# A change to a kernel

A Trainium2 kernel in Tile for eight cores. Each change is traced through the code before it is run; then its result is given, and at the end why.

## The inputs

From the reference program:

~~~python
D_MODEL = 1024
BATCH = 1
SEQ = 1024
DEPTH = 1
GRID_W = 64
N_ATT_HEADS = 8
ATT_HEAD_DIM = 64
D_ATT = N_ATT_HEADS * ATT_HEAD_DIM
WIN_H_MAX = 8
WIN_W = 16
Q_BLOCK_W = 16
KV_BLOCK_W = Q_BLOCK_W + WIN_W
N_COL_BLOCKS = GRID_W // Q_BLOCK_W
D_REC = D_MODEL
N_REC_BLOCKS = 16
REC_BLOCK = D_REC // N_REC_BLOCKS
CONV_W = 4
LRU_C = 8.0
N_DIR = 2
D_FF = 4 * D_MODEL
EPS = 1e-6
D_IN = 3 * D_ATT + 2 * D_REC + 2 * D_MODEL
SPLITS = [int(v) for v in np.cumsum([D_ATT, D_ATT, D_ATT, D_REC, D_REC, D_MODEL])]
kernel_name = "hybrid_natten_rglru_gated_encoder"
_drawn_inputs = setup_float32
def setup_float32(seed: int = 0) -> dict:
    key = jax.random.key(0)
    ks = jax.random.split(key, 20)
    f32 = jnp.float32
    nrm = lambda k, shape, fan_in: jax.random.normal(k, shape, f32) * (fan_in ** -0.5)
    x = jax.random.normal(ks[0], (BATCH, SEQ, D_MODEL), f32)
    ln1_g = 1.0 + 0.05 * jax.random.normal(ks[1], (DEPTH, D_MODEL), f32)
    w_in = nrm(ks[2], (DEPTH, D_MODEL, D_IN), D_MODEL)
    b_in = 0.02 * jax.random.normal(ks[3], (DEPTH, D_IN), f32)
    rpb = 0.02 * jax.random.normal(ks[4], (DEPTH, N_ATT_HEADS, 2 * WIN_H_MAX - 1, 2 * WIN_W - 1), f32)
    w_att_o = nrm(ks[5], (DEPTH, D_ATT, D_MODEL), D_ATT)
    conv_w = nrm(ks[6], (DEPTH, CONV_W, D_REC), CONV_W)
    conv_b = 0.02 * jax.random.normal(ks[7], (DEPTH, D_REC), f32)
    w_rg_a = nrm(ks[8], (DEPTH, N_DIR, N_REC_BLOCKS, REC_BLOCK, REC_BLOCK), REC_BLOCK)
    b_rg_a = 0.02 * jax.random.normal(ks[9], (DEPTH, N_DIR, D_REC), f32)
    w_rg_i = nrm(ks[10], (DEPTH, N_DIR, N_REC_BLOCKS, REC_BLOCK, REC_BLOCK), REC_BLOCK)
    b_rg_i = 0.02 * jax.random.normal(ks[11], (DEPTH, N_DIR, D_REC), f32)
    a_c = jax.random.uniform(ks[12], (DEPTH, N_DIR, D_REC), f32, 0.9, 0.999)
    a0 = a_c ** (1.0 / LRU_C)
    lru_lambda = jnp.log(a0) - jnp.log1p(-a0)
    w_rec_o = nrm(ks[13], (DEPTH, D_REC, D_MODEL), D_REC)
    w_out = nrm(ks[14], (DEPTH, D_MODEL, D_MODEL), D_MODEL)
    ln2_g = 1.0 + 0.05 * jax.random.normal(ks[15], (DEPTH, D_MODEL), f32)
    w_ff1 = nrm(ks[16], (DEPTH, D_MODEL, D_FF), D_MODEL)
    w_ff2 = nrm(ks[17], (DEPTH, D_FF, D_MODEL), D_FF)
    lnf_g = 1.0 + 0.05 * jax.random.normal(ks[18], (D_MODEL,), f32)
    return {"x": x, "ln1_g": ln1_g, "w_in": w_in, "b_in": b_in, "rpb": rpb,
            "w_att_o": w_att_o, "conv_w": conv_w, "conv_b": conv_b,
            "w_rg_a": w_rg_a, "b_rg_a": b_rg_a, "w_rg_i": w_rg_i, "b_rg_i": b_rg_i,
            "lru_lambda": lru_lambda, "w_rec_o": w_rec_o, "w_out": w_out,
            "ln2_g": ln2_g, "w_ff1": w_ff1, "w_ff2": w_ff2, "lnf_g": lnf_g}
def setup_float32(seed=0):
    import zlib
    import numpy as np
    out = dict(_drawn_inputs(seed))
    spreads = {}
    factors = {'rpb': 37.053, 'b_rg_a': 34.065, 'b_rg_i': 25.203}
    for name, (base, spread) in spreads.items():
        noise = np.random.default_rng([zlib.crc32(name.encode()), seed]).standard_normal(out[name].shape)
        drawn = base * np.exp(spread * noise) if base else spread * noise
        out[name] = __import__('jax').numpy.asarray(drawn.astype(out[name].dtype))
    for name, factor in factors.items():
        out[name] = (out[name] * factor).astype(out[name].dtype)
    return out
def setup_inputs():
    return {k: jnp.asarray(v).astype(jnp.bfloat16) for k, v in setup_float32(0).items()}
~~~

## The kernel

This version passes the check below. Lines that stand in the diff are not repeated here, as marked.

~~~python
import concourse.bass as bass
from concourse import mybir
from concourse.masks import make_identity
from concourse.replica_groups import get_cc_xor_peer_info
BF = mybir.dt.bfloat16
F32 = mybir.dt.float32
AF = mybir.ActivationFunctionType
OP = mybir.AluOpType
AX = mybir.AxisListType
C8 = ("core_a", "core_b", "hbm")
EPS = 1e-6
NEG = -1e30
def input_shard_spec():
    return {
        "x": (None, C8, None),
        "rpb": (None, C8, None, None),
        "conv_w": (None, None, C8),
        "conv_b": (None, C8),
        "w_rg_a": (None, None, C8, None, None),
        "b_rg_a": (None, None, C8),
        "w_rg_i": (None, None, C8, None, None),
        "b_rg_i": (None, None, C8),
        "lru_lambda": (None, None, C8),
        "w_ff1": (None, None, "hbm"),
        "w_ff2": (None, "hbm", None),
    }
def kernel(tc, ins, outs):
    nc = tc.nc
    G = [list(range(8))]
    V, S, T, P = nc.vector, nc.scalar, nc.tensor, nc.gpsimd
    import contextlib
    es = contextlib.ExitStack()
    with es:
        es.enter_context(tc.manual_schedule())
        wp = es.enter_context(tc.sbuf_pool(name="wp", bufs=1))
        wm = es.enter_context(tc.sbuf_pool(name="wm", bufs=1))
        keep = es.enter_context(tc.sbuf_pool(name="keep", bufs=1))
        psum = es.enter_context(tc.psum_pool(name="psum", bufs=4))
        dram = es.enter_context(tc.tile_pool(name="dram", bufs=1, space=bass.MemoryType.DRAM))
        ph1 = tc.sbuf_pool(name="ph1", bufs=1)
        p1 = ph1.__enter__()
        def bank(name):
            return psum.tile([128, 512], F32, tag="bank", name=name)
        def scbank(name):
            return psum.tile([128, 512], F32, tag="sc", bufs=4, name=name)
        def after(inst, other):
# ... lines 47 to 53 stand in the diff
        xs = keep.tile([128, 1024], BF, name="xs")
        ident = keep.tile([128, 128], BF, name="ident")
        ident2 = keep.tile([128, 128], BF, name="ident2")
        cols = keep.tile([128, 48], F32, name="cols")
        halfc = keep.tile([128, 48], F32, name="halfc")
        ssq = keep.tile([128, 8], F32, name="ssq")
        epst = keep.tile([128, 1], F32, name="epst")
        quart = keep.tile([128, 1], F32, name="quart")
        bq8 = keep.tile([128, 1], F32, name="bq8")
        sp = keep.tile([128, 4, 2], F32, name="sp")
        n4 = keep.tile([128, 2], F32, name="n4")
        sm = keep.tile([128, 8, 4], F32, name="sm")
        fin = keep.tile([128, 8], F32, name="fin")
        pair = keep.tile([128, 128], F32, name="pair")
        rows1 = p1.tile([8, 128], BF, name="rows1")
        rows = p1.tile([48, 128], BF, name="rows")
        diagr = p1.tile([128, 128], BF, name="diagr")
        junk = p1.tile([128, 1024], BF, name="junk")
        zero = p1.tile([128, 512], BF, name="zero")
# ... lines 73 to 82 stand in the diff
        qT = p1.tile([64, 1024], BF, name="qT")
        kT = p1.tile([64, 1024], BF, name="kT")
# ... lines 85 to 91 stand in the diff
        wu = p1.tile([128, 1024], F32, name="wu")
        uc = p1.tile([128, 1024], BF, name="uc")
        gy = p1.tile([128, 1024], BF, name="gy")
        rec = p1.tile([128, 1024], BF, name="rec")
        wi = [p1.tile([128, 8, 128], BF, name=f"wi{s}") for s in range(4)]
        hT = [p1.tile([128, 8, 256], BF, name=f"hT{j}") for j in range(4)]
        gt = [junk, p1.tile([128, 1024], BF, name="gt1")]
        watt = wm.tile([128, 4, 1024], BF, name="watt", offset=0)
        wrec = wm.tile([128, 8, 1024], BF, name="wrec", offset=8192)
        wout = wm.tile([128, 8, 1024], BF, name="wout", offset=24576)
        w1 = [wp.tile([128, 8, 512], BF, name=f"w1_{m}") for m in range(4)]
        tb = dram.tile([4, 16, 15, 32], BF, name="tb")
        neg = rec[0:64, 0:480]
        V.memset(neg, NEG)
        V.memset(epst[:], EPS)
        V.memset(rows[:], 0.0)
        V.memset(zero[:], 0.0)
        V.memset(quart[:], 0.25)
        V.memset(upad[:, 0:2], 0.0)
        V.memset(upad[:, 1026:1028], 0.0)
        nc.scalar.dma_start(out=xs[:], in_=ins["x"][0])
        nc.scalar.dma_start(out=rows1[:], in_=ins["ln1_g"][0].rearrange("(a c) -> a c", c=128))
        pid = nc.sync.partition_id()
        make_identity(nc, ident[:])
        S.activation(fin[:, 0:1], epst[:], AF.Sqrt)
        w_in = ins["w_in"][0].rearrange("(k p) c -> p k c", p=128)
        w_big = w_in[:, :, 1536:5632].rearrange("p k (s c) -> p k s c", s=4)
        w_qkv = w_in[:, :, 0:1536].rearrange("p k (s c) -> p k s c", s=3)
        b_in = ins["b_in"]
        bqkv = b_in[:, 0:1536].rearrange("o (s c) -> o s c", s=3)
        nc.sync.dma_start(out=wi[0][:], in_=w_big[:, :, 0, bass.ds(pid * 128, 128)])
# ... lines 123 to 129 stand in the diff
        nc.gpsimd.dma_start(out=rows[24:32, :], in_=ins["ln2_g"][0].rearrange("(a c) -> a c", c=128))
        nc.gpsimd.dma_start(out=rows[5:9, :], in_=ins["conv_w"][0])
        nc.gpsimd.dma_start(out=rows[9:10, :], in_=ins["conv_b"][:])
        nc.gpsimd.dma_start(out=rows[10:12, :], in_=ins["b_rg_a"][0])
        nc.gpsimd.dma_start(out=rows[12:14, :], in_=ins["b_rg_i"][0])
        tap = tb[:]
        rp = ins["rpb"][0, 0]
        def tbap(off, dims):
            return bass.AP(tensor=tap.tensor, offset=tap.offset + off, ap=dims)
        def rpap(off, dims):
            return bass.AP(tensor=rp.tensor, offset=rp.offset + off, ap=dims)
        CS, NS = 480, 7680
        for n in (1, 2):
            nc.sync.dma_start(out=tbap(n * NS, [[CS + 1, 16], [32, 15], [1, 16]]),
                              in_=rpap(7, [[0, 16], [31, 15], [1, 16]]))
        nc.sync.dma_start(out=tbap(0, [[32, 15], [CS, 8], [1, 16]]),
                          in_=rpap(15, [[31, 15], [-1, 8], [1, 16]]))
        nc.sync.dma_start(out=tbap(8 * CS, [[CS + 1, 8], [32, 15], [1, 16]]),
                          in_=rpap(7, [[0, 8], [31, 15], [1, 16]]))
        nc.sync.dma_start(out=tbap(3 * NS + 8, [[CS + 1, 8], [32, 15], [1, 16]]),
# ... lines 150 to 156 stand in the diff
        V.scalar_tensor_tensor(hown[:, 4:8, :].rearrange("p a b -> p (a b)"), xs[:, 512:1024], 1.0, xs[:, 512:1024],
# ... lines 158 to 164 stand in the diff
        V.tensor_copy(cols[:, 16:24], pst1[:])
        ccm = tc.collective(
            replica_groups=G, sems=8,
# ... lines 168 to 174 stand in the diff
                            cols[:, 16 + 2 * j:18 + 2 * j].unsqueeze(2).broadcast_to([128, 2, 128]), OP.mult)
            inc = cc.remote_dma_broadcast_einops(
                hT[j][:], hown[:, 2 * j:2 * j + 2, :].rearrange("p k f -> p (k f)"),
                remote_sem=cc.sems[j], repeat="R p f -> S p R f")
        gathered = cc.last_trigger
        P.memset(wg[:], 0.0)
        for b in range(2):
            for gi, nm in enumerate(("w_rg_a", "w_rg_i")):
                nc.gpsimd.dma_start(
                    out=wg[b * 64:(b + 1) * 64, 2 * gi:2 * gi + 2, b * 64:(b + 1) * 64],
                    in_=ins[nm][0][:, b].rearrange("d c e -> c d e"),
                )
        V.memset(bias_[0][:], NEG)
        V.memset(bias_[1][:], NEG)
        def bload(h):
            for rl in range(8):
# ... lines 191 to 201 stand in the diff
        V.tensor_scalar(halfc[:, 0:16], cols[:, 0:16], 0.5, None, OP.mult)
        V.tensor_scalar(bq8[:], cols[:, 0:1], 0.125, None, OP.mult)
        lam = cols[:, 14:16]
        V.tensor_scalar(sp[:, 0], lam, -1.0, 0.0, OP.mult, OP.max)
        V.scalar_tensor_tensor(sp[:, 1], lam, -1.0, lam, OP.mult, OP.min)
        for j in range(4):
            V.tensor_scalar(diag[:, j, :], ident[:], cols[:, 5 + j:6 + j], None, OP.mult)
        S.activation(sp[:, 1], sp[:, 1], AF.Exp)
        S.activation(sp[:, 2], sp[:, 1], AF.Ln, bias=1.0)
# ... lines 211 to 229 stand in the diff
            return T.matmul(ps[:].rearrange("p (a b) -> p a b", a=4), w,
                            hT[j][:, 4 * n:4 * n + 4, kk * 128:(kk + 1) * 128],
                            start=(j == 0 and kk == 0), stop=(j == 3 and kk == 1))
        Ms = [lambda k: wi[0][:, k, :], lambda k: wqk[:, k].rearrange("p s c -> p (s c)")]
        zps = [[bank(f"z{m}{n}") for n in range(2)] for m in range(2)]
        for j in range(4):
            for m in range(2):
                for n in range(2):
                    for kk in range(2):
                        zmm(zps[m][n], Ms[m](2 * j + kk), j, n, kk)
        stream = []
        def ld(out, in_, extra=None):
            d = nc.sync.dma_start(out=out, in_=in_)
            if len(stream) >= 4:
                after(d, stream[-4])
            if extra is not None:
                after(d, extra)
            stream.append(d)
# ... lines 248 to 254 stand in the diff
                ld(t[:, k], v[:, k])
        v1 = ins["w_ff1"][0].rearrange("(k p) c -> p k c", p=128)
        for m in range(4):
            for kq in range(4):
                ld(w1[m][:, 2 * kq:2 * kq + 2], v1[:, 2 * kq:2 * kq + 2, m * 512:(m + 1) * 512])
        for n in range(2):
            V.tensor_scalar(upad[:, 2 + n * 512:2 + (n + 1) * 512], zps[0][n][:], cols[:, 1:2], None, OP.add)
        for n in range(2):
            sl = slice(n * 512, (n + 1) * 512)
            S.activation(qT[:, sl].rearrange("p (m r c) -> p r m c", m=4, r=8)[:, ::-1],
                         zps[1][n][0:64, :].rearrange("p (r m c) -> p r m c", r=8, m=4), AF.Identity, bias=bq8[0:64], scale=0.125)
            S.activation(kT[:, sl], zps[1][n][64:128, :], AF.Identity, bias=cols[64:128, 0:1])
        for n in range(2):
            cb = bank(f"cv{n}")
# ... lines 269 to 281 stand in the diff
            h, n = divmod(i, 4)
            sc[i] = scbank(f"sc{i}")
            c0 = cstart[n]
# ... lines 285 to 290 stand in the diff
        def norm(i):
# ... lines 292 to 317 stand in the diff
                zmm(ps, w[:, k, :], k // 2, n, k % 2)
            return ps
        def square(d):
# ... lines 321 to 421 stand in the diff
        cc.wait_inc(cc.sems[5], i5, acquire=[attR[:]])
        ccm.__exit__(None, None, None)
        ph1.__exit__(None, None, None)
        p2 = es.enter_context(tc.sbuf_pool(name="p2", bufs=1, reuse_waits="tile"))
        w2 = [p2.tile([128, 4, 1024], BF, name=f"w2_{g}") for g in range(4)]
        lnf = p2.tile([128, 512], BF, name="lnf")
        attK = p2.tile([128, 4, 128], BF, name="attK")
        mix = p2.tile([128, 8, 128], BF, name="mix")
        t1 = [p2.tile([128, 256], F32, name=f"t1{g}") for g in range(4)]
        t2 = [p2.tile([128, 256], F32, name=f"t2{g}") for g in range(2)]
        x2 = p2.tile([128, 2, 512], F32, name="x2")
        x2b = p2.tile([128, 2, 512], BF, name="x2b")
        x2T = p2.tile([128, 8, 128], BF, name="x2T")
        junk2 = p2.tile([128, 512], BF, name="junk2")
        act = p2.tile([128, 16, 128], BF, name="act")
        actp = p2.tile([128, 16, 128], BF, name="actp")
        x2Tp = p2.tile([128, 8, 128], BF, name="x2Tp")
        pps = p2.tile([128, 2, 512], BF, name="pps")
        ppr = p2.tile([128, 2, 512], BF, name="ppr")
        allo = p2.tile([128, 2, 8, 512], BF, name="allo")
        y = [p2.tile([128, 512], F32, name=f"y{h}") for h in range(2)]
        yl = [p2.tile([128, 512], F32, name=f"yl{h}") for h in range(2)]
        ob = [p2.tile([128, 512], BF, name=f"ob{h}") for h in range(2)]
        c2m = tc.collective(replica_groups=G, shared_outs=[allo[:], x2Tp[:], ppr[:]], sems=5)
        c2 = c2m.__enter__()
        def swap(dst, src, sem):
            for arm in tc.SwitchCoreId([mybir.EngineType.Pool], n=128):
                peer = get_cc_xor_peer_info(arm.logical, 1, node_id_4=arm.node_id_4)
                back = get_cc_xor_peer_info(arm.logical ^ 1, 1, node_id_4=arm.node_id_4)
                c2.remote_dma(dst, src, remote_sem=sem, pid=peer.peer_pid,
                              routing_id=peer.peer_routing_id, dma_engine_mask=peer.peer_dma_mask)
                c2.wait_inc(sem, bin(back.peer_dma_mask).count("1"), acquire=[dst])
        rls = [p2.tile([128, 512], BF, name=f"rl{i}") for i in range(2)]
        v2 = ins["w_ff2"][0].rearrange("(k p) c -> p k c", p=128)
        for g in range(4):
            for k in range(4):
# ... lines 458 to 464 stand in the diff
                T.matmul(ps[n * 64:(n + 1) * 64, :], lhsT[:, h * 64:(h + 1) * 64], rhs[:, n * 512:(n + 1) * 512],
                         start=start, stop=stop, tile_position=(0, n * 64))
        for h in range(2):
            halves(po[h], ident2[:], xs[:], h, True, False)
        for g in range(4):
            yr = bank(f"yr{g}")
            for m in (2 * g, 2 * g + 1):
                for k in range(8):
                    T.matmul(yr[:, (m % 2) * 128:(m % 2 + 1) * 128], wrec[:, k, m * 128:(m + 1) * 128], recR[:, k, :],
                             start=(k == 0), stop=(k == 7))
# ... lines 475 to 482 stand in the diff
                for k in range(4):
                    T.matmul(ya[:, (m % 2) * 128:(m % 2 + 1) * 128], watt[:, k, m * 128:(m + 1) * 128], attK[:, k, :],
                             start=(k == 0), stop=(k == 3))
            V.scalar_tensor_tensor(t2[g % 2][:], gaR[:, 2 * g:2 * g + 2].rearrange("p a b -> p (a b)"), 1.0,
                                   ya[:, 0:256], OP.add, OP.mult)
            V.tensor_tensor(mix[:, 2 * g:2 * g + 2].rearrange("p a b -> p (a b)"), t1[g][:], t2[g % 2][:], OP.add)
        for ks in (range(0, 6), range(6, 8)):
            for h in range(2):
                for k in ks:
                    halves(po[h], mix[:, k, :], wout[:, k, :], h, False, k == 7)
        x2Tv = x2T[:].rearrange("p (n c) (h t) -> p c n h t", n=2, h=2)
        lnv = cols[:, 24:32].rearrange("p (n c) -> p c n", n=2)
        for cp in range(2):
            for h in range(2):
                S.activation(x2b[:, h, cp * 256:(cp + 1) * 256], po[h][:, cp * 256:(cp + 1) * 256], AF.Copy, scale=0.5)
                px = psum.tile([128, 2, 128], BF, tag="sc", bufs=4, name=f"px{cp}{h}")
                for t in range(2):
                    T.transpose(px[:, t, :], x2b[:, h, (2 * cp + t) * 128:(2 * cp + t + 1) * 128], ident[:])
                V.tensor_tensor(x2Tv[:, 2 * cp:2 * cp + 2, :, h, :], px[:].rearrange("p c (n t) -> p c n t", n=2),
                                lnv[:, 2 * cp:2 * cp + 2].unsqueeze(3).broadcast_to([128, 2, 2, 64]), OP.mult)
        swap(x2Tp[:], x2T[:], c2.sems[2])
        for h in range(2):
            V.tensor_scalar(x2[:, h], po[h][:], 0.5, None, OP.mult)
            S.activation(junk2[:], x2[:, h], AF.Square, accum_out=ssq[:, 3 + h:4 + h])
        korder = (0, 1, 4, 5, 2, 3, 6, 7)
        for who, (xt, at) in enumerate(((x2T, act), (x2Tp, actp))):
            for mg in range(4):
                fb = bank(f"f{who}{mg}")
                for mi in range(4):
                    for k in korder:
                        T.matmul(fb[:, mi * 128:(mi + 1) * 128], w1[mg][:, k, mi * 128:(mi + 1) * 128], xt[:, k, :],
                                 start=(k == korder[0]), stop=(k == korder[-1]))
                rl_ = rls[mg % 2]
                S.activation(rl_[:], fb[:], AF.Relu)
                V.tensor_tensor(at[:, 4 * mg:4 * mg + 4].rearrange("p a b -> p (a b)"), rl_[:], rl_[:], OP.mult)
                if who == 0 and mg == 1:
                    psq = scbank("psq")
                    T.matmul(psq[:, 0:2], pair[:], ssq[:, 3:5], start=True, stop=True)
                    V.tensor_scalar(fin[:, 4:6], psq[:, 0:2], 1.0 / 1024, EPS, OP.mult, OP.add)
                    V.reciprocal(fin[:, 6:8], fin[:, 4:6])
        for h in range(2):
            pp = bank(f"pp{h}")
            for k in range(16):
                halves(pp, actp[:, k, :], w2[k // 4][:, k % 4, :], h, k == 0, k == 15)
            S.copy(pps[:, h], pp[:])
            swap(ppr[:, h], pps[:, h], c2.sems[3 + h])
        def finish(h):
            psf = scbank(f"psf{h}")
            T.matmul(psf[:, 0:1], pair[:], ssq[:, 6 + h:7 + h], start=True, stop=True)
            S.activation(fin[:, h:h + 1], psf[:, 0:1], AF.Sqrt, scale=1.0 / 1024, bias=epst[:])
            V.reciprocal(fin[:, 2 + h:3 + h], fin[:, h:h + 1])
            S.activation(ob[h][:, 0:192], yl[h][:, 0:192], AF.Copy, scale=fin[:, 2 + h:3 + h])
            V.tensor_scalar(ob[h][:, 192:512], yl[h][:, 192:512], fin[:, 2 + h:3 + h], None, OP.mult)
            for arm in tc.SwitchCoreId([mybir.EngineType.Pool], n=128):
                r = arm.logical % 8
                if r == 0:
                    total = 0
                    for q in range(1, 8):
                        peer = get_cc_xor_peer_info(arm.logical + q, q, node_id_4=arm.node_id_4)
                        total += bin(peer.peer_dma_mask).count("1")
                    c2.wait_inc(c2.sems[h], total, acquire=[allo[:, h]])
                else:
                    peer = get_cc_xor_peer_info(arm.logical, r, node_id_4=arm.node_id_4)
                    c2.remote_dma(allo[:, h, r], ob[h][:], remote_sem=c2.sems[h], pid=peer.peer_pid,
                                  routing_id=peer.peer_routing_id, dma_engine_mask=peer.peer_dma_mask)
            orow = outs[0][0].rearrange("(r h t) (n c) -> h n t r c", r=8, h=2, n=2)[h]
            with tc.If(pid == 0):
                for n in range(2):
                    nc.sync.dma_start(out=orow[n][:, 0], in_=ob[h][n * 64:(n + 1) * 64, :])
                for n in range(2):
                    nc.sync.dma_start(out=orow[n][:, 1:8], in_=allo[n * 64:(n + 1) * 64, h, 1:8])
        S.activation(fin[:, 0:1], epst[:], AF.Sqrt)
        for h in range(2):
            pf = bank(f"pf{h}")
            V.scalar_tensor_tensor(x2[:, h], ppr[:, h], fin[:, 6 + h:7 + h], x2[:, h], OP.mult, OP.add)
            for k in range(16):
                halves(pf, act[:, k, :], w2[k // 4][:, k % 4, :], h, k == 0, k == 15)
                if h == 1 and k == 9:
                    finish(0)
            V.scalar_tensor_tensor(y[h][:], pf[:], fin[:, 6 + h:7 + h], x2[:, h], OP.mult, OP.add)
            S.activation(junk2[:], y[h][:], AF.Square, accum_out=ssq[:, 6 + h:7 + h])
            V.tensor_tensor(yl[h][:], y[h][:], lnf[:], OP.mult)
        finish(1)
        c2m.__exit__(None, None, None)
~~~

## The check

Each version is built for the chip and then run in the instruction-level simulator with its race detector on. The run must end, and the outputs must be finite and agree with the reference within bounds. A version can fail by a data race, a semaphore race, a deadlock, NaN or inf, wrong values, a read of memory that it has not written, or a refusal by the build. The simulator fills memory that was never written with NaN and refuses most reads of bytes that still belong to an earlier tile. Tile gives a tile its slot at its first write; tiles of one tag take their slots in the order in which the code first writes them, while other ready work may be reordered; a deadlock over slots is found when the kernel is built. The race detector takes semaphore waits and drains, with what follows from them, as order. Queue order serves between TensorE's matmuls and transposes, except in the row-tile case below; on another engine it does not order a compute instruction's write after an earlier compute instruction's read, whatever the distance. It also counts as data races, when nothing orders them, two engines on one PSUM bank and 32-partition quadrant, reads included; two matmuls from different row tiles of one tiling mode into one bank and quadrant; and two Pool instructions in which different Q7 cores both read or both write the same 16 partitions, the cores being counted from each operand's start partition. A wait on an engine's compute instruction covers its earlier compute instructions. Most reads of SBUF or PSUM bytes last written under another tensor's name are refused, padding included.

## Change 1, to the kernel above

~~~diff
--- before.py
+++ after.py
@@ -47,7 +47,7 @@
             tc.add_manual_dep(inst.ins, other.ins.name,
                               mybir.DependencyInfo(mybir.DependencyClass.Sync, mybir.DependencyReason.DATA),
                               reason="weight load pacing")
-        attR = keep.tile([64, 8, 128], BF, name="attR")
+        attR = keep.tile([128, 8, 64], BF, name="attR")
         recR = keep.tile([128, 8, 128], BF, name="recR")
         gaR = keep.tile([128, 8, 128], BF, name="gaR")
         grR = keep.tile([128, 8, 128], BF, name="grR")
@@ -73,10 +73,10 @@
         hown = p1.tile([128, 8, 128], BF, name="hown")
         diag = p1.tile([128, 4, 128], BF, name="diag")
         wg = p1.tile([128, 4, 128], BF, name="wg")
-        sel = p1.tile([128, 4, 2, 128], BF, name="sel")
         wqk = p1.tile([128, 8, 2, 64], BF, name="wqk")
         wv = p1.tile([128, 8, 64], BF, name="wv")
-        vnat = p1.tile([128, 8, 64], BF, name="vnat")
+        vTs = p1.tile([128, 512], BF, name="vTs")
+        wp2 = p1.tile([128, 1024], F32, name="wp2")
         upad = p1.tile([128, 1028], BF, name="upad")
         bias_ = [p1.tile([128, 1552], BF, name=f"bias{h}") for h in range(2)]
         bias = [b[:, 0:1536].rearrange("p (n k) -> p n k", n=4) for b in bias_]
@@ -85,7 +85,7 @@
         vsb = p1.tile([128, 4, 4, 64], BF, name="vsb")
         prs = [p1.tile([128, 384], BF, name=f"pr{i}") for i in range(4)] + [bias_[0][:, i * 384:(i + 1) * 384] for i in range(4)]
         pTs = [p1.tile([128, 3, 128], BF, name=f"pT{i}") for i in range(4)]
-        attT = p1.tile([64, 1024], BF, name="attT")
+        attT = p1.tile([128, 512], BF, name="attT")
         ta = [p1.tile([128, 1024], F32, name=f"ta{d}") for d in range(2)]
         ti = [p1.tile([128, 1024], BF, name=f"ti{d}") for d in range(2)]
         a2 = [p1.tile([128, 1024], F32, name=f"a2{d}") for d in range(2)]
@@ -123,7 +123,8 @@
         nc.gpsimd.dma_start(out=tb[:].rearrange("n c d k -> (n c) (d k)"), in_=neg)
         nc.sync.dma_start(out=rows[1:5, :], in_=b_in[0, 1536:5632].rearrange("(s c) -> s c", s=4)[:, bass.ds(pid * 128, 128)])
         nc.sync.dma_start(out=rows[0:1, :].rearrange("o (s c) -> o s c", s=2), in_=bqkv[:, 0:2, bass.ds(pid * 64, 64)])
-        nc.sync.dma_start(out=rows[32:33, 0:64], in_=bqkv[:, 2, bass.ds(pid * 64, 64)])
+        nc.sync.dma_start(out=rows[32:33, :].rearrange("o (s c) -> o s c", s=2),
+                          in_=bqkv[:, 2, bass.ds(pid * 64, 64)].unsqueeze(1).broadcast_to([1, 2, 64]))
         for s in range(2):
             nc.sync.dma_start(out=wqk[:, :, s, :], in_=w_qkv[:, :, s, bass.ds(pid * 64, 64)])
         nc.gpsimd.dma_start(out=rows[14:16, :], in_=ins["lru_lambda"][0])
@@ -150,7 +151,7 @@
                           in_=rpap(7, [[0, 8], [31, 15], [1, 16]]))
         nc.sync.dma_start(out=tbap(8 * CS + 3 * NS + 16, [[32, 15], [CS, 8], [1, 16]]),
                           in_=rpap(7, [[31, 15], [-1, 8], [1, 16]]))
-        wb = bank("warm")
+        wb = scbank("warm")
         for _ in range(9):
             T.matmul(wb[:], zero[:, 0:128], zero[:], start=True, stop=True)
         S.activation(junk[:, 0:512], xs[:, 0:512], AF.Square, accum_out=ssq[:, 0:1])
@@ -158,7 +159,7 @@
                                OP.mult, OP.mult, accum_out=ssq[:, 7:8])
         V.tensor_tensor(ssq[:, 0:1], ssq[:, 0:1], ssq[:, 7:8], OP.add)
         S.activation(ssq[:, 1:2], ssq[:, 0:1], AF.Sqrt, scale=1.0 / 1024, bias=epst[:])
-        pst1 = psum.tile([128, 8], BF, tag="bank", name="pst1")
+        pst1 = psum.tile([128, 8], BF, tag="sc", bufs=4, name="pst1")
         T.transpose(pst1[:], rows1[:], ident[0:8, 0:8])
         V.reciprocal(ssq[:, 2:3], ssq[:, 1:2])
         V.tensor_scalar(diagr[:], ident[:], ssq[:, 2:3], None, OP.mult)
@@ -168,7 +169,7 @@
             shared_outs=[t[:] for t in hT] + [attR[:], recR[:], gaR[:], grR[:]])
         cc = ccm.__enter__()
         for j in range(4):
-            ph = psum.tile([128, 2, 128], F32, tag="bank", name=f"ph{j}")
+            ph = psum.tile([128, 2, 128], F32, tag="sc", bufs=4, name=f"ph{j}")
             for kk in range(2):
                 T.matmul(ph[:, kk, :], xs[:, (2 * j + kk) * 128:(2 * j + kk + 1) * 128], diagr[:], start=True, stop=True)
             V.tensor_tensor(hown[:, 2 * j:2 * j + 2, :], ph[:],
@@ -191,11 +192,12 @@
                 R = 8 * h + rl
                 rs = min(max(R - 4, 0), 8)
                 k0, d0 = rs - 4 * h, rs - R + 7
-                nc.gpsimd.dma_start(
+                bl = (nc.scalar if h == 0 and rl % 2 else nc.gpsimd).dma_start(
                     out=bias[h][(7 - rl) * 16:(8 - rl) * 16, :, k0 * 32:(k0 + 8) * 32],
                     in_=tap[:, :, d0:d0 + 8, :].rearrange("n c d k -> c n (d k)"),
                 )
-        pst = psum.tile([128, 48], BF, tag="bank", name="pst")
+            return bl
+        pst = psum.tile([128, 48], BF, tag="sc", bufs=4, name="pst")
         T.transpose(pst[:], rows[:], ident[0:48, 0:48])
         V.tensor_copy(cols[:, 0:16], pst[:, 0:16])
         V.tensor_copy(cols[:, 24:48], pst[:, 24:48])
@@ -211,19 +213,14 @@
         V.tensor_tensor(sp[:, 3], sp[:, 0], sp[:, 2], OP.add)
         V.tensor_scalar(n4[:], sp[:, 3], -4.0, None, OP.mult)
         S.activation(fin[:, 1:2], epst[:], AF.Tanh)
-        wb2 = bank("warm2")
+        wb2 = scbank("warm2")
         for _ in range(8):
             T.matmul(wb2[:], zero[:, 0:128], zero[:], start=True, stop=True)
-        bload(0)
-        P.memset(sel[:], 0.0)
-        for n, c0 in enumerate((0, 8, 24, 32)):
-            for par in range(2):
-                P.tensor_copy(sel[:, n, par, par * 64:(par + 1) * 64].rearrange("p (r c) -> p r c", r=2),
-                              ident[:].rearrange("p (r c) -> p r c", r=2)[:, :, c0:c0 + 32])
+        bias0 = bload(0)
+        bload(1)
         P.tensor_scalar(ident2[:], ident[:], 2.0, None, OP.mult)
         for q in range(2):
             P.tensor_tensor(pair[:, q * 64:(q + 1) * 64], ident[:, 0:64], ident[:, 64:128], OP.add)
-        bload(1)
         for j in range(4):
             cc.wait_inc(cc.sems[j], inc, acquire=[hT[j][:]])
         def zmm(ps, w, j, n, kk):
@@ -248,7 +245,7 @@
             return d
         ld(wv[:], w_qkv[:, :, 2, bass.ds(pid * 64, 64)], gathered)
         for s in range(1, 4):
-            ld(wi[s][:], w_big[:, :, s, bass.ds(pid * 128, 128)])
+            ld(wi[s][:], w_big[:, :, s, bass.ds(pid * 128, 128)], bias0 if s == 1 else None)
         for t, nm, kt in ((watt, "w_att_o", 4), (wrec, "w_rec_o", 8), (wout, "w_out", 8)):
             v = ins[nm][0].rearrange("(k p) c -> p k c", p=128)
             for k in range(kt):
@@ -269,13 +266,14 @@
             for j in range(4):
                 T.matmul(cb[:], diag[:, j, :], upad[:, n * 512 + j:n * 512 + j + 512], start=(j == 0), stop=(j == 3))
             V.tensor_scalar(uc[:, n * 512:(n + 1) * 512], cb[:], cols[:, 9:10], None, OP.add)
-        vb = scbank("vb")
-        def vproj(r0):
-            for R in range(r0, r0 + 4):
-                for k in range(8):
-                    j, kk = divmod(k, 2)
-                    T.matmul(vb[:, R * 64:(R + 1) * 64], hT[j][:, R, kk * 128:(kk + 1) * 128], wv[:, k, :],
-                             start=(k == 0), stop=(k == 7))
+        vps = scbank("vT")
+        def vproj(ks):
+            for k in ks:
+                j, kk = divmod(k, 2)
+                for n in range(2):
+                    T.matmul(vps[n * 64:(n + 1) * 64, :].rearrange("p (a b) -> p a b", a=4), wv[:, k, :],
+                             hT[j][:, 4 * n:4 * n + 4, kk * 128:(kk + 1) * 128],
+                             start=(k == 0), stop=(k == 7), tile_position=(0, n * 64))
         cstart = [0, 8, 24, 32]
         sc = {}
         def scores(i):
@@ -285,6 +283,7 @@
             T.matmul(sc[i][:, 0:384], ident[:], bias[h][:, n, :], start=True, stop=False)
             kv = kT[:].rearrange("p (r c) -> p r c", c=64)[:, 4 * h:4 * h + 12, c0:c0 + 32]
             T.matmul(sc[i][:, 0:384].rearrange("p (a b) -> p a b", b=32), qT[:, i * 128:(i + 1) * 128], kv, start=False, stop=True)
+        def rmax(i):
             V.tensor_reduce(sm[:, i, 0:1], sc[i][:, 0:384], AX.X, OP.max, negate=True)
         def expo(i):
             S.activation(prs[i][:], sc[i][:, 0:384], AF.Exp, bias=sm[:, i, 0:1], accum_out=sm[:, i, 1:2])
@@ -292,26 +291,30 @@
             V.reciprocal(sm[:, i, 2:3], sm[:, i, 1:2])
             V.tensor_scalar(prs[i][:], prs[i][:], sm[:, i, 2:3], None, OP.mult)
         avs = {}
-        def pv(i):
-            h, n = divmod(i, 4)
-            if n == 0:
-                avs[h] = bank(f"av{h}")
+        def pv(i0):
+            h, n0 = divmod(i0, 4)
+            if n0 == 0:
+                avs[h] = scbank(f"av{h}")
             for t in range(3):
-                T.matmul(avs[h][0:64, n * 128:(n + 1) * 128], vsb[:, h + t, n, :], pTs[i % 4][:, t, :],
-                         start=(t == 0), stop=(t == 2))
+                for n in (n0, n0 + 1):
+                    T.matmul(avs[h][(n % 2) * 64:(n % 2 + 1) * 64, (n // 2) * 128:(n // 2 + 1) * 128],
+                             vsb[:, h + t, n, :], pTs[n][:, t, :],
+                             start=(t == 0), stop=(t == 2), tile_position=(0, (n % 2) * 64))
         def attout(h):
             S.activation(
-                attT[:, h * 512:(h + 1) * 512].rearrange("p (r n c) -> p n r c", r=8, n=4)[:, :, ::-1],
-                avs[h][0:64, :].rearrange("p (n r c) -> p n r c", n=4, r=8), AF.Identity, bias=cols[0:64, 32:33])
-        def gates(d):
-            for dst, gi in ((ta[d], 0), (ti[d], 1)):
-                for n in range(2):
-                    sl = slice(n * 512, (n + 1) * 512)
-                    gp = bank(f"g{gi}{d}{n}")
-                    T.matmul(gp[:], wg[:, 2 * gi + d, :], uc[:, sl], start=True, stop=True)
-                    S.activation(dst[:, sl], gp[:], AF.Tanh, bias=halfc[:, 10 + 2 * gi + d:11 + 2 * gi + d], scale=0.5)
-            P.tensor_tensor(wu[:], ti[d][:], uc[:], OP.mult)
-            P.tensor_tensor(ti[d][:], wu[:], uc[:], OP.add)
+                attT[:, h * 256:(h + 1) * 256].rearrange("p (r n c) -> p n r c", r=8, n=2)[:, :, ::-1],
+                avs[h][:, 0:256].rearrange("p (n r c) -> p n r c", n=2, r=8), AF.Identity, bias=cols[:, 32:33])
+        gps = {}
+        def gmm(gi, d, n):
+            gp = gps[gi, d, n] = bank(f"g{gi}{d}{n}")
+            T.matmul(gp[:], wg[:, 2 * gi + d, :], uc[:, n * 512:(n + 1) * 512], start=True, stop=True)
+        def gact(gi, d):
+            for n in range(2):
+                S.activation((ta, ti)[gi][d][:, n * 512:(n + 1) * 512], gps[gi, d, n][:], AF.Tanh,
+                             bias=halfc[:, 10 + 2 * gi + d:11 + 2 * gi + d], scale=0.5)
+        def gated(d):
+            P.tensor_tensor(wp2[:], ti[d][:], uc[:], OP.mult)
+            P.tensor_tensor(ti[d][:], wp2[:], uc[:], OP.add)
         def zhalf(w, n, name):
             ps = bank(name)
             for k in range(8):
@@ -321,101 +324,124 @@
             V.tensor_scalar(ta[d][:], ta[d][:], 1.0, None, OP.min)
             V.tensor_tensor(a2[d][:], ta[d][:], ta[d][:], OP.mult)
         hdir = [rec, ti[1]]
-        def recur(d):
+        def rmul(d):
             V.tensor_tensor(wu[:], ti[d][:], a2[d][:], OP.mult)
+        def rscan(d):
             if d == 0:
                 V.tensor_tensor_scan(hdir[d][:], ta[d][:], wu[:], 0.0, OP.mult, OP.add)
             else:
                 V.tensor_tensor_scan(hdir[d][:, ::-1], ta[d][:, ::-1], wu[:, ::-1], 0.0, OP.mult, OP.add)
         def ptr(i):
-            ptp[i] = psum.tile([128, 3, 128], BF, tag="bank", name=f"ptp{i}")
+            ptp[i] = psum.tile([128, 3, 128], BF, tag="sc", bufs=4, name=f"ptp{i}")
             for t in range(3):
                 T.transpose(ptp[i][:, t, :], prs[i][:, t * 128:(t + 1) * 128], ident[:])
         def ptc(i):
-            if i < 4:
+            if i % 2 == 0:
                 V.tensor_copy(pTs[i % 4][:], ptp[i][:])
             else:
                 S.copy(pTs[i % 4][:], ptp[i][:])
         ptp = {}
         def decay(d):
             S.activation(ta[d][:], ta[d][:], AF.Exp, bias=n4[:, d:d + 1], scale=n4[:, d:d + 1])
-        vproj(0)
+        def sqrtm(d):
+            S.activation(a2[d][:], a2[d][:], AF.Sqrt, bias=quart[:], scale=-0.25)
+        def gate_out(w, g, ps, col):
+            for n in range(2):
+                S.activation(g[:, n * 512:(n + 1) * 512], ps[n][:], AF.Tanh, bias=halfc[:, col:col + 1], scale=0.5)
+        vproj(range(0, 3))
+        gmm(0, 0, 0)
+        vproj(range(3, 4))
+        gmm(0, 0, 1)
+        gmm(1, 0, 0)
+        gmm(1, 0, 1)
+        gact(0, 0)
+        decay(0)
+        gact(1, 0)
+        gated(0)
+        vproj(range(4, 8))
+        V.tensor_copy(vTs[:], vps[:])
+        for gi in range(2):
+            for n in range(2):
+                gmm(gi, 1, n)
+        gact(0, 1)
+        decay(1)
+        gact(1, 1)
+        gated(1)
+        square(0)
         scores(0)
+        scores(1)
+        rmax(0)
+        rmax(1)
+        vtp = psum.tile([128, 4, 4, 64], BF, tag="sc", bufs=4, name="vtp")
+        for gl in range(2):
+            for n in range(4):
+                for b in range(2):
+                    T.transpose(vtp[:, 2 * b + gl, n, :],
+                                vTs[b * 64:(b + 1) * 64, :].rearrange("p (r c) -> p r c", c=64)
+                                [:, gl * 4:gl * 4 + 4, cstart[n]:cstart[n] + 32],
+                                ident[b * 64:(b + 1) * 64, b * 64:(b + 1) * 64])
+        V.tensor_copy(vsb[:], vtp[:])
         expo(0)
-        gates(0)
-        decay(0)
-        vproj(4)
-        V.tensor_copy(vnat[:].rearrange("p r d -> p (r d)"), vb[:])
-        scores(1)
         expo(1)
-        norm(0)
-        for n2 in range(2):
-            vk = bank(f"vk{n2}")
-            for nn in range(2):
-                n = 2 * n2 + nn
-                for par in range(2):
-                    T.matmul(vk[:, nn * 256:(nn + 1) * 256].rearrange("p (g d) -> p g d", g=4), sel[:, n, par, :],
-                             vnat[:].rearrange("p (g t) d -> p g t d", t=2)[:, :, par, :],
-                             start=(par == 0), stop=(par == 1))
-            V.tensor_copy(vsb[:, :, 2 * n2:2 * n2 + 2, :].rearrange("p g n d -> p n g d"),
-                          vk[:].rearrange("p (n g d) -> p n g d", n=2, g=4))
-        gates(1)
-        decay(1)
+        square(1)
         scores(2)
         scores(3)
-        square(0)
+        rmax(2)
+        rmax(3)
+        norm(0)
         norm(1)
         expo(2)
         expo(3)
-        yps = [zhalf(wi[1], 0, "zy0")]
-        square(1)
+        yps = [zhalf(wi[1], n, f"zy{n}") for n in range(2)]
+        norm(2)
+        norm(3)
+        sqrtm(0)
+        rmul(0)
+        sqrtm(1)
+        rscan(0)
+        for n in range(2):
+            S.activation(gy[:, n * 512:(n + 1) * 512], yps[n][:], AF.Gelu_apprx_tanh, bias=cols[:, 2:3])
+        gap = [zhalf(wi[2], n, f"zga{n}") for n in range(2)]
+        gate_out(wi[2], gt[0], gap, 3)
         scores(4)
         scores(5)
-        for d in range(2):
-            S.activation(a2[d][:], a2[d][:], AF.Sqrt, bias=quart[:], scale=-0.25)
-        yps.append(zhalf(wi[1], 1, "zy1"))
-        recur(0)
-        for n in range(2):
-            S.activation(gy[:, n * 512:(n + 1) * 512], yps[n][:], AF.Gelu_apprx_tanh, bias=cols[:, 2:3])
-        gps = [zhalf(wi[2], 0, "zga0"), zhalf(wi[2], 1, "zga1")]
+        rmax(4)
+        rmax(5)
+        rmul(1)
         scores(6)
-        norm(2)
         scores(7)
-        norm(3)
-        for n in range(2):
-            S.activation(gt[0][:, n * 512:(n + 1) * 512], gps[n][:], AF.Tanh, bias=halfc[:, 3:4], scale=0.5)
-        recur(1)
+        rmax(6)
+        rmax(7)
         for i in range(4, 8):
             expo(i)
-        gps = [zhalf(wi[3], 0, "zgr0"), zhalf(wi[3], 1, "zgr1")]
-        for n in range(2):
-            S.activation(gt[1][:, n * 512:(n + 1) * 512], gps[n][:], AF.Tanh, bias=halfc[:, 4:5], scale=0.5)
-        V.tensor_tensor(rec[:], rec[:], ti[1][:], OP.add)
-        V.tensor_tensor(rec[:], rec[:], gy[:], OP.mult)
         for i in range(4):
             ptr(i)
             ptc(i)
-        norm(4)
-        norm(5)
-        for i in range(4):
+        rscan(1)
+        grp = [zhalf(wi[3], 0, "zgr0")]
+        for i in (0, 2):
             pv(i)
         attout(0)
+        grp.append(zhalf(wi[3], 1, "zgr1"))
+        V.tensor_tensor(rec[:], rec[:], ti[1][:], OP.add)
+        V.tensor_tensor(rec[:], rec[:], gy[:], OP.mult)
+        for i in range(4, 8):
+            norm(i)
         for i in range(4, 8):
             ptr(i)
             ptc(i)
-            if i < 6:
-                norm(i + 2)
-        for i in range(4, 8):
+        for i in (4, 6):
             pv(i)
         attout(1)
+        gate_out(wi[3], gt[1], grp, 4)
         def a2a(dst, src, sem):
             return cc.remote_dma_broadcast_einops(
                 dst[:], src[:].rearrange("p (s f) -> p s f", s=8), remote_sem=cc.sems[sem],
                 rearrange="R p S f -> S p R f")
         i6 = a2a(gaR, gt[0], 6)
         i4 = a2a(recR, rec, 4)
+        i5 = a2a(attR, attT, 5)
         i7 = a2a(grR, gt[1], 7)
-        i5 = a2a(attR, attT, 5)
         cc.wait_inc(cc.sems[4], i4, acquire=[recR[:]])
         cc.wait_inc(cc.sems[6], i6, acquire=[gaR[:]])
         cc.wait_inc(cc.sems[7], i7, acquire=[grR[:]])
@@ -458,7 +484,8 @@
                 ld(w2[g][:, k], v2[:, 4 * g + k])
         for n in range(2):
             ld(lnf[n * 64:(n + 1) * 64], ins["lnf_g"][n * 512:(n + 1) * 512].unsqueeze(0).broadcast_to([64, 512]))
-        ar = attR[:].rearrange("p (a b) f -> p a b f", b=2)
+        ar = attR[:].rearrange("p (k b) f -> p k b f", b=2)
+        kr = attK[:].rearrange("p k (x n c) -> p k x n c", x=4, n=2)
         po = [bank(f"po{h}") for h in range(2)]
         def halves(ps, lhsT, rhs, h, start, stop):
             for n in range(2):
@@ -475,8 +502,10 @@
             V.scalar_tensor_tensor(t1[g][:], grR[:, 2 * g:2 * g + 2].rearrange("p a b -> p (a b)"), 1.0,
                                    yr[:, 0:256], OP.add, OP.mult)
             if g == 1:
-                V.tensor_copy(attK[0:64], ar[:, :, 0, :])
-                V.tensor_copy(attK[64:128], ar[:, :, 1, :])
+                for hp in range(2):
+                    for n in range(2):
+                        V.tensor_copy(kr[hp * 64:(hp + 1) * 64, :, :, n, :],
+                                      ar[n * 64:(n + 1) * 64, :, hp, :].rearrange("p k (x c) -> p k x c", c=16))
         for g in range(4):
             ya = scbank(f"ya{g}")
             for m in (2 * g, 2 * g + 1):
~~~

### Trace

1. The hunks, in order.
 - `attR` goes from [64,8,128] to [128,8,64].
 - `sel` and `vnat` go; `vTs` and `wp2` arrive; `attT` becomes [128,512].
 - `rows[32]` is filled with the V bias twice by a broadcast DMA.
 - `warm`, `pst1`, `ph{j}`, `pst` and `warm2` move from tag "bank" to tag "sc" (four slots each).
 - `bload` uses two queues and returns its last DMA, and `bload(1)` moves up; `wi[1]` waits on `bias0`.
 - `vproj` now writes a transposed V into `vps` in two column tiles.
 - `rmax` is split from `scores`; `pv` takes pairs of column blocks; `attout` uses 128 partitions.
 - Gates split into `gmm`, `gact` and `gated`; `recur` into `rmul` and `rscan`; `ptp` moves to "sc".
 - The main sequence is rewritten, with eight row-range transposes per half `b` into `vtp`; sends 5 and 7 swap places.
 - `attK` is assembled by four copies.

2. Space per partition. Gone: `sel` 2048 B and `vnat` 1024 B; `attT` shrinks 2048 to 1024, `attR` likewise. Added: `vTs` 1024 B, `wp2` 4096 B. The net is −2048−1024−1024−1024+1024+4096 = 0. Total growth is nil, with 1024 B moved from `keep` to `p1`.

3. V bias. `bqkv[:, 2, ...]` is [1,64]; `unsqueeze(1).broadcast_to([1, 2, 64])` matches `rows[32:33, :]` split as s=2, c=64. Both are on one partition. `V.tensor_copy(cols[:, 24:48], pst[:, 24:48])` puts it in `cols[:,32]`, so partitions 0–63 and 64–127 hold the same 64 biases. That suits `bias=cols[:, 32:33]` in `attout`.

4. Is the "sc" ring free of a cycle? Writing order from `vps`: vT, sc0, sc1, vtp fill four slots. sc2 needs vT's release: `V.tensor_copy(vTs[:], vps[:])`, issued earlier. Counted as if the slots passed on in writing order, sc3 needs `expo(0)`, sc4 `expo(1)`, sc5 the `vsb` copy, sc6 `expo(2)`, sc7 `expo(3)`; each stands above its taker. ptp0–3 take sc4–7 after `expo(4..7)`. av0 takes ptp0's slot, ptp4–6 those of ptp1–3, ptp7 that of av0 (`attout(0)` is above), av1 that of ptp4. No release stands below its taker.

5. "bank" ring: z00, z01, z10, z11, then cv0, cv1 (after the `upad` adds), g000 and g001 (after the qT/kT activations), g100 and g101 (after the `uc` adds). g010 needs `gact(0,0)`, printed earlier, and g110 needs `gact(1,0)`. zy0/zy1 follow `gact(0,1)`, zga0/zga1 follow `gact(1,1)`, zgr0/zgr1 follow the Gelu reads. It closes.

6. `vproj`, k=0, n=0: stationary `wv[:, 0, :]` is [128,64], moving is four cores' 128 tokens, N=512, output partitions 0–63. n=1 writes partitions 64–127. K is 128, so both are row tile 0, in different column tiles. `start=(k == 0)` clears bits on two quadrants only; per the Trainium skill's PSUM page, groups in different quadrants of a bank are independent. k=7 closes both, and the copy follows. The intervening `gmm` writes other banks.

7. `pv(0)`: n=0 to partitions 0–63, cols 0–127; n=1 to 64–127, same columns. t=0 starts, t=1 and t=2 add. `pv(2)` starts at cols 128–255 and clears bits of the earlier, finished groups, whose data stays. K=128 again, one row tile. Correct.

8. `attT` and `attK`. In `attout`, column h·256 + r·32 + idx·16 + c and partition half par, with block n = 2·idx+par. The cut s=8 gives two grid rows, 64 columns per destination. On receipt, x = row·2+idx and n = par give 128 tokens in row order; head 2k+hp goes to partitions hp·64. The four copies agree, and send 5 is waited for before phase 2.

9. `bload` and pool ops. The `nc.scalar` and `nc.gpsimd` DMAs fill `bias[0]` rows; readers in `scores` carry Tile's dependencies on all eight. Aliased `prs[4..7]` in `bias_[0]` are first written by `expo(4)`, after `scores(0..3)`. `wp2` is written and read by Pool, partitions aligned, and Tile supplies the wait between the two.

10. Transposes into `vtp`. `vtp = psum.tile([128, 4, 4, 64], BF, ...)` is 1024 × 2 B = 2048 B, exactly one bank. First trip, gl=0, n=0, b=0: input `vTs[0:64, :]` rows 0–3, columns 0–31, K=64, 128 columns; identity `ident[0:64, 0:64]`; output `vtp[:, 0, 0, :]`, all 128 partitions, bytes 0–127. Second trip, b=1: input `vTs[64:128, :]`, identity `ident[64:128, 64:128]`; output `vtp[:, 2, 0, :]`, all 128 partitions, bytes 1024–1151.

11. Question: do these two have something that orders them? The operands of the first start at partition 0, those of the second at partition 64, both with 64 rows. The TensorE page of the Trainium skill ties the row tile to the operands' start partition, so they are row tiles 0 and 64 of one 64-row tiling. Both write all four quadrants of the same bank. The order would have to come from the queue, which the check says does not serve across row tiles, and the PSUM page says such writes collide. No wait stands between the two `T.transpose` calls, and Tile gives two TensorE instructions queue order only, with that exception.

12. Later trips: gl=0, n=1 gives b=0 and b=1 again (bytes 512g + 128n of the same bank), and the last, gl=1, n=3, writes g=1 and g=3 at the bank's ends of those groups. Sixteen transposes alternate the row tile, so every neighbouring pair has the conflict. Disjoint bytes do not help, as the rule is by bank and quadrant.

13. Could the build refuse first? The input is [64, 4, 32], three-dimensional, as a transposed operand, giving 128 columns; output dtype equals input dtype, BF. Nothing printed shows a rule against it. Indices otherwise agree: g = 2b+gl, columns `cstart[n]` to +32, partition 32·row+col, as `vsb[:, h + t, n, :]` needs.

14. Weighing: slots, space, layouts and accumulation flags close. The alternate row tiles in `vtp` collide on every schedule, since program order itself alternates them. Values would look right, so the race detector is the expected reporter. The forecast is a data race on a PSUM bank; the remaining doubt is the builder's view of the three-dimensional transpose input.

Verdict before the run: it fails with a data race (chance of passing: 7 in 100).

### Result

The version was refused by the build.

~~~text
AssertionError: matmul: the stationary operand (lhsT) lowers to [[512, 64], [64, 4], [1, 32]], which must be a [K, M] pattern with exactly one free dimension (got 3 dims including the partition dim); slice or rearrange lhsT so its free dims merge (the compiler back end: "RHS AP can only have one free dimension")
~~~

## Trying a fix

The message describes `lhsT`, the input of the first `T.transpose` into `vtp`: [512, 64] is 64 partitions of `vTs`, [64, 4] four grid rows 64 elements apart, [1, 32] a 32-column window. Rows and columns do not merge, since 32 differs from 64, and without a DoubleRow `perf_mode` a stationary operand takes one free dimension. The `vTs` view cut by `cstart[n]` set it off; step 13 doubted it. A repair can store each window contiguously, which the copy out of `vps` can do. The collision of steps 10 to 12 lies behind it. Transposing both halves together with K=128 gives columns (b, d) from one row tile and cures that too; two PSUM tiles would also part the halves, but with twice the transposes and another slot. The other printed stationary operands have one free dimension.

~~~diff
--- before.py
+++ after.py
@@ -76,5 +76,5 @@
         wqk = p1.tile([128, 8, 2, 64], BF, name="wqk")
         wv = p1.tile([128, 8, 64], BF, name="wv")
-        vTs = p1.tile([128, 512], BF, name="vTs")
+        vTs = p1.tile([128, 4, 8, 32], BF, name="vTs")
         wp2 = p1.tile([128, 1024], F32, name="wp2")
         upad = p1.tile([128, 1028], BF, name="upad")
@@ -360,5 +360,6 @@
         gated(0)
         vproj(range(4, 8))
-        V.tensor_copy(vTs[:], vps[:])
+        for n in range(4):
+            V.tensor_copy(vTs[:, n], vps[:].rearrange("p (r c) -> p r c", c=64)[:, :, cstart[n]:cstart[n] + 32])
         for gi in range(2):
             for n in range(2):
@@ -373,13 +374,11 @@
         rmax(0)
         rmax(1)
-        vtp = psum.tile([128, 4, 4, 64], BF, tag="sc", bufs=4, name="vtp")
+        vtp = psum.tile([128, 2, 4, 128], BF, tag="sc", bufs=4, name="vtp")
         for gl in range(2):
             for n in range(4):
-                for b in range(2):
-                    T.transpose(vtp[:, 2 * b + gl, n, :],
-                                vTs[b * 64:(b + 1) * 64, :].rearrange("p (r c) -> p r c", c=64)
-                                [:, gl * 4:gl * 4 + 4, cstart[n]:cstart[n] + 32],
-                                ident[b * 64:(b + 1) * 64, b * 64:(b + 1) * 64])
-        V.tensor_copy(vsb[:], vtp[:])
+                T.transpose(vtp[:, gl, n, :],
+                            vTs[:, n, gl * 4:gl * 4 + 4, :].rearrange("p r c -> p (r c)"), ident[:])
+        for b in range(2):
+            V.tensor_copy(vsb[:, 2 * b:2 * b + 2], vtp[:, :, :, b * 64:(b + 1) * 64])
         expo(0)
         expo(1)
~~~

Each stationary operand becomes 128 contiguous elements on 128 partitions, so the pattern is [K, M] and every transpose has one row tile. `vtp` stays 2048 B, one bank and one slot, so the ring order of step 4 stands. `vTs` grows by 1024 B per partition; the printed tiles leave room. Half b still lands in groups 2b and 2b+1 of `vsb`. The remaining risk is a second fault in the long rewritten sequence that the refusal hid. Chance of passing: 77 in 100.

The patched version passed the check.

The run confirms that the build accepts the flattened operand and that the check passes; the patched version was not run on a chip. The patch cures both the refused pattern and the row-tile conflict, with no added waits. It gives up the separate transposes per half, eight now standing for sixteen, and one copy each way: four copies now fill `vTs` and two fill `vsb`. No run reported the conflict or tested its cure alone.

## Why change 1 failed

The Trainium skill's TensorE page gives a transpose as `out = in.T @ identity`, so the data is the stationary operand. That this operand may have exactly one free dimension comes from the message, which quotes the compiler back end. Before the change, V was regrouped by matmuls with `sel[:, n, par, :]` as the stationary operand, a plain slice, while the multi-dimensional view of `vnat` was the moving one.

On a chip. The build refuses this version, so no program exists and nothing reaches a chip.

The trace in hindsight. Step 13 went wrong. It wrote the operand down as "[64, 4, 32], three-dimensional", then rested on "Nothing printed shows a rule against it", which does not show that the build accepts it. Step 10 had already counted the same input as "K=64, 128 columns" without working out its steps, 64 and 1, which would have shown that the 128 columns do not form one run.

The printed code gave a sign. Multi-dimensional patterns stand on moving operands and outputs, as in `hT[j][:, 4 * n:4 * n + 4, ...]`, while the stationary operand built from two free dims is flattened first: `wqk[:, k].rearrange("p s c -> p (s c)")`. In the earlier transposes the data is a plain slice such as `prs[i][:, t * 128:(t + 1) * 128]`.

Step 8 also misplaced a wait, with no bearing on the refusal: `cc.wait_inc(cc.sems[5], i5, acquire=[attR[:]])` only declares the count and holds no engine; the later copies out of `attR` in phase 2 do wait for send 5.

Steps 10 to 12 recount correctly (2048 B, sixteen transposes). Their conflict follows from the check's stated rule, but step 14 ranked it first although the build comes before the race detector. The refused version never reached the detector, and the patched version has no second row tile in `vtp`, so no run bears on that forecast.

To carry over. When a change gives a matmul or a transpose a new stationary operand, lower that operand to its steps and counts: without a DoubleRow `perf_mode`, its free dims must merge into one. In a transpose the data is the stationary operand. Settle what the build would refuse before ranking a race.
